# A change to a kernel

A Trainium2 kernel in Tile. Each change is traced through the code before it is run; then its result is given, and at the end why.

## The inputs

From the reference program:

~~~python
D_MODEL = 1024
BATCH = 1
SEQ = 512
DEPTH = 2
MIX_A = D_MODEL // 2
RET_HEADS = 4
RET_HEAD_DIM = (D_MODEL - MIX_A) // RET_HEADS
RET_WIDTH = RET_HEADS * RET_HEAD_DIM
IN_COLS = 2 * MIX_A + 4 * RET_WIDTH
CONV_WIDTH = 31
RET_CHUNK = 128
ROPE_BASE = 10000.0
S5_GROUP = 16
S5_GROUPS = D_MODEL // S5_GROUP
S5_STATE = 64
D_FF = 4 * D_MODEL
N_EVEN = (DEPTH + 1) // 2
N_ODD = DEPTH // 2
EPS = 1e-6
kernel_name = "hybrid_conv_retention_s5_adaln_encoder"
_drawn_inputs = setup_inputs
def setup_inputs(seed: int = 0) -> dict:
    key = jax.random.key(seed)
    ks = jax.random.split(key, 32)
    f32 = jnp.float32
    def nrm(k, shape, scale):
        return jax.random.normal(k, shape, f32) * scale
    P, G, Cg = S5_STATE, S5_GROUPS, S5_GROUP
    return {
        "x": nrm(ks[0], (BATCH, SEQ, D_MODEL), 1.0),
        "c": nrm(ks[1], (BATCH, D_MODEL), 1.0),
        "norm_g": 1.0 + nrm(ks[2], (DEPTH, 2, D_MODEL), 0.05),
        "ada_w": nrm(ks[3], (DEPTH, D_MODEL, 6 * D_MODEL), 0.5 * D_MODEL ** -0.5),
        "ada_b": nrm(ks[4], (DEPTH, 6 * D_MODEL), 0.02),
        "w_in": nrm(ks[5], (N_EVEN, D_MODEL, IN_COLS), D_MODEL ** -0.5),
        "conv_w": nrm(ks[6], (N_EVEN, CONV_WIDTH, MIX_A), CONV_WIDTH ** -0.5),
        "conv_b": nrm(ks[7], (N_EVEN, MIX_A), 0.02),
        "cln_g": 1.0 + nrm(ks[8], (N_EVEN, MIX_A), 0.05),
        "cln_b": nrm(ks[9], (N_EVEN, MIX_A), 0.02),
        "w_out": nrm(ks[10], (N_EVEN, MIX_A + RET_WIDTH, D_MODEL), (MIX_A + RET_WIDTH) ** -0.5),
        "s5_lam_re": -0.5 + nrm(ks[11], (N_ODD, 2, G, P), 0.01),
        "s5_lam_im": math.pi * jnp.arange(P, dtype=f32) + nrm(ks[12], (N_ODD, 2, G, P), 0.01),
        "s5_log_step": jax.random.uniform(ks[13], (N_ODD, 2, G), f32,
                                          math.log(1e-3), math.log(1e-1)),
        "s5_b_re": nrm(ks[14], (N_ODD, 2, G, P, Cg), (2 * Cg) ** -0.5),
        "s5_b_im": nrm(ks[15], (N_ODD, 2, G, P, Cg), (2 * Cg) ** -0.5),
        "s5_c_re": nrm(ks[16], (N_ODD, 2, G, Cg, P), 0.5),
        "s5_c_im": nrm(ks[17], (N_ODD, 2, G, Cg, P), 0.5),
        "s5_d": nrm(ks[18], (N_ODD, D_MODEL), 1.0),
        "w_glu_a": nrm(ks[19], (N_ODD, D_MODEL, D_MODEL), D_MODEL ** -0.5),
        "w_glu_b": nrm(ks[20], (N_ODD, D_MODEL, D_MODEL), D_MODEL ** -0.5),
        "w_fc1": nrm(ks[21], (DEPTH, D_MODEL, D_FF), D_MODEL ** -0.5),
        "w_fc2": nrm(ks[22], (DEPTH, D_FF, D_MODEL), D_FF ** -0.5),
        "norm_f": 1.0 + nrm(ks[23], (D_MODEL,), 0.05),
    }
def setup_inputs(seed=0):
    import zlib
    import numpy as np
    out = dict(_drawn_inputs(seed))
    spreads = {}
    factors = {'conv_b': 8.0,
     'cln_g': 7.474,
     'cln_b': 27.933,
     's5_lam_re': 200.0,
     's5_lam_im': 27.128,
     's5_log_step': 37.392,
     's5_b_re': 37.008,
     's5_b_im': 36.624,
     's5_c_re': 35.352,
     's5_c_im': 36.2}
    for name, (base, spread) in spreads.items():
        noise = np.random.default_rng([zlib.crc32(name.encode()), seed]).standard_normal(out[name].shape)
        drawn = base * np.exp(spread * noise) if base else spread * noise
        out[name] = jnp.asarray(drawn.astype(out[name].dtype))
    for name, factor in factors.items():
        out[name] = (out[name] * factor).astype(out[name].dtype)
    return out
~~~

## The kernel

This version passes the check below. Parts that the changes do not touch are left out, as marked.

~~~python
import math
import numpy as np
import concourse.bacc as bacc
import concourse.bass as bass
import concourse.tile as tile
from concourse import mybir
from contextlib import ExitStack
from concourse.bass_utils import run_bass_kernel_spmd as _run
F32 = mybir.dt.float32
F32R = mybir.dt.float32r
I32 = mybir.dt.int32
AF = mybir.ActivationFunctionType
ALU = mybir.AluOpType
MUL, ADD, SUB = ALU.mult, ALU.add, ALU.subtract
P = 128
S = 512
D = 1024
NT = D // P
FF = 4096
HEADS = 4
TAPS = 31
G = 64
L = 8
NK = S // L
EPS = 1e-6
def _units(w):
    k, m = w.shape
    v = w.reshape(k // 1024, 8, P, m // P, P)
    return np.ascontiguousarray(v.transpose(3, 0, 2, 1, 4)).reshape(m // P, k // 1024, P, 1024)
# ... lines 30 to 48 left out
def _layout(i):
# ... lines 50 to 78 left out
    o["bt"] = np.tile(bt.transpose(1, 0, 2, 3), (1, 8, 1, 1))
# ... lines 80 to 84 left out
def _fit(fn, lo, hi, deg):
    x = np.cos(np.pi * (np.arange(400) + 0.5) / 400) * (hi - lo) / 2 + (hi + lo) / 2
    return np.polynomial.Chebyshev.fit(x, fn(x), deg, domain=[lo, hi]).convert(
        kind=np.polynomial.Polynomial).coef
class Kern:
    def __init__(self, tc, a):
        self.tc, self.nc, self.a = tc, tc.nc, a
        self.bg = []
        self.debt = 0.0
        self.fill = []
        self.pin = False
        self.stack = ExitStack()
    def step(self, us):
        self.debt += us
        while self.debt > 0 and self.bg:
            try:
                c = next(self.bg[0])
                self.debt -= c
                self.spent = getattr(self, 'spent', 0) + c
            except StopIteration:
                self.bg.pop(0)
        if not self.bg:
            self.debt = 0.0
    def drain(self, until=None):
        while self.bg and (until is None or until in self.bg):
            self.step(1.0)
    def psum(self):
        return self.pp.tile([P, 512], F32, name="ps", tag="ps")
    def work(self, shape=(P, 512), dt=F32):
        return self.wk.tile(list(shape), dt, name="wk", tag="wk")
    def mm(self, out, lhsT, rhs, start=True, stop=True, **kw):
        i = self.nc.tensor.matmul(out, lhsT=lhsT, rhs=rhs, start=start, stop=stop, **kw)
        if self.pin:
            self.tc.keep_in_program_order(i)
        return i
    def load(self, out, src):
        self.tc.keep_in_program_order(self.nc.sync.dma_start(out, src))
    def load_unit(self, src):
        raw = self.raw.tile([P, 1024], F32, name="raw", tag="raw")
        self.load(raw, src)
        return raw
    def split_unit(self, raw):
        nc = self.nc
        hi = self.wh.tile([P, 1024], F32R, name="wh", tag="wh")
        lo = self.wl.tile([P, 1024], F32R, name="wl", tag="wl")
        nc.scalar.copy(hi, raw)
        nc.vector.tensor_tensor(lo, raw, hi.bitcast(F32), SUB)
        return hi, lo
    def unit(self, src):
        return self.split_unit(self.load_unit(src))
    def mm3(self, ps, w, k, x, first, last):
        hi, lo = w[0][:, k * P:(k + 1) * P], w[1][:, k * P:(k + 1) * P]
        self.mm(ps, hi, x[0], first, False)
        self.mm(ps, hi, x[1], False, False)
        self.mm(ps, lo, x[0], False, last)
    def gemm(self, srcs, xs, done, group=1, korder=range(8), pace=0.0):
# ... lines 141 to 143 left out
        while m < len(srcs):
            g = gs[min(gi, len(gs) - 1)]
            gi += 1
            part = srcs[m:m + g]
            ws = [self.unit(s) for s in part]
            pss = [self.psum() for _ in part]
            ks = list(korder)
            for n, k in enumerate(ks):
                for w, ps in zip(ws, pss):
                    self.mm3(ps, w, k, xs[k], n == 0, n == len(ks) - 1)
            for j, ps in enumerate(pss):
# ... lines 155 to 157 left out
    def split(self, src, dst=None, tag=("hh", "hl")):
        nc = self.nc
        hi = self.hp.tile([P, 512], F32R, name=tag[0], tag=tag[0])
        lo = self.hp.tile([P, 512], F32R, name=tag[1], tag=tag[1])
        nc.scalar.copy(hi, src)
        nc.vector.tensor_tensor(lo, src, hi.bitcast(F32), SUB)
        return hi, lo
    def col_sums(self, ps, col, tiles):
        for b in range(4):
            for n, t in enumerate(tiles):
                self.mm(ps[:, col + b:col + b + 1], t[:, b * P:(b + 1) * P], self.one,
                        n == 0, n == len(tiles) - 1)
    def rsqrt(self, ps, n, scale):
        nc = self.nc
        v = self.sm.tile([P, 16], F32, name="rv", tag="rv")[:, :n]
        r = self.sm.tile([P, 16], F32, name="rr", tag="rr")[:, :n]
        t = self.sm.tile([P, 16], F32, name="rt", tag="rt")[:, :n]
# ... lines 175 to 182 left out
    def bcast(self, ps, v):
        for b in range(4):
            self.mm(ps[:, b * P:(b + 1) * P], v[:, b:b + 1].broadcast_to([P, P]), self.ident)
    def add_sq(self, i, t):
        nc = self.nc
        if i == 0:
            self.ssq = self.acc.tile([P, 512], F32, name="ssq", tag="ssq")
            nc.scalar.activation(self.ssq, t, AF.Square)
        else:
            sq = self.work()
            nc.scalar.activation(sq, t, AF.Square)
            nc.vector.tensor_tensor(self.ssq, self.ssq, sq, ADD)
    def rstd(self):
        fill, self.fill = self.fill, []
        done = []
        if fill:
            done.append(self.ada_mm(fill[0]))
        ps = self.psum()
        self.col_sums(ps, 0, [self.ssq])
        r = self.rsqrt(ps, 4, 1.0 / D)
        if fill:
            done.append(self.ada_mm(fill[1]))
        pb = self.psum()
        self.bcast(pb, r)
        for d in done:
            self.ada_end(*d)
        return pb
    def norm_tile(self, i, pb, gs, sh, f32=False):
        nc = self.nc
        t = self.work()
        nc.vector.scalar_tensor_tensor(t, self.x[i], gs[:, i:i + 1], pb, MUL, MUL)
        if f32:
            h = self.work()
            nc.scalar.activation(h, t, AF.Identity, bias=sh[:, i:i + 1])
            return h
        hi = self.hp.tile([P, 512], F32R, name="hh", tag="hh")
        lo = self.hp.tile([P, 512], F32R, name="hl", tag="hl")
        nc.scalar.activation(hi, t, AF.Identity, bias=sh[:, i:i + 1])
        nc.vector.scalar_tensor_tensor(lo, t, sh[:, i:i + 1], hi.bitcast(F32), ADD, SUB)
        return hi, lo
    def ada_load(self, l, n):
        return [self.load_unit(self.a["adn"][l, n, h]) for h in range(2)]
    def ada_mm(self, blk):
        l, n, raws = blk
        ps = self.psum()
        for h in range(2):
            for g in range(4):
                self.mm(ps[32 * g:32 * g + 32, 0:256], self.cT[:, 4 * h + g:4 * h + g + 1].broadcast_to([P, 32]),
                        raws[h][:, g * 256:(g + 1) * 256], h == 0, h == 1, tile_position=(0, 32 * g))
        row = self.sm.tile([P, 256], F32, name="adr", tag="adr", bufs=3)
        self.nc.scalar.copy(row, ps[:, 0:256])
        return l, n, ps, row
    def ada_end(self, l, n, ps, row):
        nc = self.nc
        for j in range(2):
            self.mm(ps[:, j:j + 1], row[:, j * P:(j + 1) * P], self.sel)
        q = l * 48 + 2 * n
        i = nc.vector.tensor_tensor(self.mod[:, q:q + 2], ps[:, 0:2], self.adab[:, q:q + 2], ADD)
        if self.pin:
            self.tc.keep_in_program_order(i)
        w, c = n // 4, 2 * (n % 4)
        if w in (1, 4):
            c += (2 * l + (w == 4)) * NT
            nc.vector.scalar_tensor_tensor(self.gs[:, c:c + 2], self.mod[:, q:q + 2], 1.0,
                                           self.ng[:, c:c + 2], ADD, MUL)
    def ada(self, blk):
        self.ada_end(*self.ada_mm(blk))
    def ada_bg(self, l, ns):
        for n in ns:
            blk = (l, n, self.ada_load(l, n))
            yield 0.0
            self.ada(blk)
            yield 0.2
    def ada_fill(self, l, n):
        self.fill = [(l, n + i, self.ada_load(l, n + i)) for i in range(2)]
    def modc(self, l, w):
        return self.mod[:, l * 48 + w * 8:l * 48 + w * 8 + 8]
    def gsc(self, l, w):
        return self.gs[:, (2 * l + w) * NT:(2 * l + w + 1) * NT]
    def mixer0(self):
        nc, tc, a = self.nc, self.tc, self.a
        with tc.tile_pool(name="mx", bufs=1) as mx:
            cvw = mx.tile([P, 4 * TAPS], F32, name="cvw")
            cvp = mx.tile([P, 12], F32, name="cvp")
# ... lines 267 to 271 left out
            def ld(n):
                return [(0, n, self.ada_load(0, n)), (0, n + 4, self.ada_load(0, n + 4))]
            cur = ld(0)
            pb = self.rstd()
            hs = []
            for n in range(4):
                for blk in cur:
                    self.ada(blk)
                for i in (2 * n, 2 * n + 1):
                    hs.append(self.norm_tile(i, pb, self.gsc(0, 0), self.modc(0, 0)))
                if n == 0:
                    ws = [self.unit(s) for s in order[:4]]
                    pss = [self.psum() for _ in ws]
                if n < 3:
                    cur = ld(n + 1)
                for k in (2 * n, 2 * n + 1):
                    for w, ps in zip(ws, pss):
                        self.mm3(ps, w, k, hs[k], k == 0, k == 7)
            del cur
            self.load(cvw, a["cvw"])
            self.load(cvp, a["cvp"])
            mx2 = self.stack.enter_context(tc.tile_pool(name="mx2", bufs=1))
            rope = mx2.tile([P, 2, S], F32, name="rope")
            acc = [None] * 4
            sig = {}
            def conv(i, ap):
                ac = mx.tile([P, S], F32, name=f"cacc{i}", tag=f"cacc{i}")
                acc[i] = ac
                nc.scalar.activation(ac, ap[:, 0:S], AF.Identity, bias=cvp[:, i:i + 1],
                                     scale=cvw[:, i * TAPS:i * TAPS + 1])
                for t in range(1, TAPS):
                    nc.vector.scalar_tensor_tensor(ac, ap[:, t:t + S], cvw[:, i * TAPS + t:i * TAPS + t + 1],
                                                   ac, MUL, ADD)
                    yield 0.66
            def av_done(m, ps):
                i = m // 2
                if m % 2 == 0:
                    sg = self.work()
                    nc.scalar.activation(sg, ps, AF.Sigmoid)
                    sig[i] = sg
                    return
                ap = mx.tile([P, S + 30], F32, name="apad", tag="apad", bufs=2)
                nc.gpsimd.memset(ap[:, 0:15], 0.0)
                nc.gpsimd.memset(ap[:, S + 15:S + 30], 0.0)
                nc.vector.tensor_tensor(ap[:, 15:S + 15], ps, sig[i], MUL)
                self.bg.append(conv(i, ap))
            self.bg2 = self.ada_bg(0, list(range(8, 22)))
            def bg2():
                next(self.bg2, None)
            for m, ps in enumerate(pss):
                av_done(m, ps)
            self.gemm(order[4:], hs, lambda m, ps: (av_done(m + 4, ps), bg2()), pace=3.2)
            self.load(rope, a["k_rope"])
            qk = {}
            def rope_done(which):
                def f(m, ps):
                    t1 = self.work()
                    t2 = self.work()
                    sw = self.work()
                    nc.scalar.copy(sw[0:64], ps[64:128])
                    nc.scalar.copy(sw[64:128], ps[0:64])
                    nc.vector.tensor_tensor(t1, ps, rope[:, 0, :], MUL)
                    nc.vector.tensor_tensor(t2, sw, rope[:, 1, :], MUL)
                    r = mx2.tile([P, S], F32, name=f"{which}{m}", tag=f"{which}{m}")
                    nc.vector.tensor_tensor(r, t1, t2, ADD)
                    qk[which, m] = r
                    bg2()
                return f
            self.gemm([a["w_qk"][i, 0] for i in range(4)], hs, rope_done("q"), pace=2.6)
            self.gemm([a["w_qk"][4 + i, 0] for i in range(4)], hs, rope_done("k"), pace=2.6)
            vps = [self.psum() for _ in range(4)]
            for u in range(4):
                hi, lo = self.unit(a["w_v"][u])
                for kk in range(2):
                    k = 2 * u + kk
                    for t in range(4):
                        hh, hl = hs[k][0][:, t * P:(t + 1) * P], hs[k][1][:, t * P:(t + 1) * P]
                        wh, wl = hi[:, kk * 512:(kk + 1) * 512], lo[:, kk * 512:(kk + 1) * 512]
                        self.mm(vps[t], hh, wh, k == 0, False)
                        self.mm(vps[t], hh, wl, False, False)
                        self.mm(vps[t], hl, wh, False, k == 7)
                self.step(3.8)
                bg2()
            vt = []
            for t in range(4):
                v = mx2.tile([P, S], F32, name=f"v{t}", tag=f"v{t}")
                nc.scalar.copy(v, vps[t])
                vt.append(v)
            gt = {}
            def g_done(m, ps):
                sg = self.work()
                nc.scalar.activation(sg, ps, AF.Sigmoid)
                g = mx2.tile([P, S], F32, name=f"g{m}", tag=f"g{m}")
                nc.vector.tensor_tensor(g, ps, sg, MUL)
                gt[m] = g
            def load_dec(h):
                dec = mx2.tile([P, 896], F32, name="dec", tag="dec", bufs=3)
                self.load(dec, a["k_dec"][:, h, :])
                return dec
            decs = [load_dec(0), load_dec(1)]
# ... lines 372 to 374 left out
            def scores(h):
                pm[h] = []
                dec = decs.pop(0)
                if h < 2:
                    decs.append(load_dec(h + 2))
                for j in range(4):
                    ps = self.psum()
                    self.mm(ps, qk["k", h][:, j * P:(j + 1) * P], qk["q", h])
                    t = mx2.tile([P, S], F32, name="pm", tag="pm", bufs=6)
                    nc.vector.tensor_tensor(t, ps, dec[:, (3 - j) * P:(3 - j) * P + S], MUL)
                    pm[h].append(t)
            def values(h):
                rp = self.psum()
                for j in range(4):
                    self.mm(rp, vt[j][:, h * P:(h + 1) * P], pm[h][j], j == 0, j == 3)
                sq = self.work()
                nc.scalar.activation(sq, rp, AF.Square)
                nc.vector.tensor_tensor(gt[h], rp, gt[h], MUL)
                self.col_sums(stat, 4 * h, [sq])
            def gate_unit(m):
                self.gemm([a["w_g"][m, 0]], hs, lambda _, ps: g_done(m, ps), pace=2.0)
            as_ = []
            def ln_mean():
                pm_ = self.psum()
                for i in range(4):
                    self.mm(pm_, self.mean.broadcast_to([P, P]), acc[i], i == 0, i == 3)
                sqs = []
                for i in range(4):
                    nc.vector.tensor_tensor(acc[i], acc[i], pm_, SUB)
                    self.add_sq(i, acc[i])
            def ln_norm():
                ps = self.psum()
                self.col_sums(ps, 0, [self.ssq])
                r = self.rsqrt(ps, 4, 1.0 / 512)
                pb = self.psum()
                self.bcast(pb, r)
                for i in range(4):
                    nc.vector.scalar_tensor_tensor(acc[i], acc[i], cvp[:, 4 + i:5 + i], pb, MUL, MUL)
                    sg = self.work()
                    nc.scalar.activation(sg, acc[i], AF.Sigmoid, bias=cvp[:, 8 + i:9 + i])
                    nc.vector.scalar_tensor_tensor(acc[i], acc[i], cvp[:, 8 + i:9 + i], sg, ADD, MUL)
                    as_.append(self.split(acc[i]))
            scores(0)
            for h in range(HEADS):
# ... lines 419 to 431 left out
            for h in range(HEADS):
                pb = self.psum()
                self.bcast(pb, r[:, 4 * h:4 * h + 4])
                nc.vector.tensor_tensor(gt[h], gt[h], pb, MUL)
                rs.append(self.split(gt[h]))
            gate = self.modc(0, 2)
            def o_done(m, ps):
                xn = self.xp.tile([P, S], F32, name="x", tag="x")
                nc.vector.scalar_tensor_tensor(
                    xn.rearrange("p (j k) -> p k j", j=L), ps.rearrange("p (k j) -> p k j", j=L),
                    gate[:, m:m + 1], self.x[m].rearrange("p (k j) -> p k j", j=L), MUL, ADD)
                self.x[m] = xn
                self.add_sq(m, xn)
                bg2()
                if m == 4:
                    for _ in self.bg2:
                        pass
                    self.ada_fill(0, 22)
            self.gemm([a["w_out"][m, 0] for m in range(8)], as_ + rs, o_done, group=[4, 1])
            self.stack.pop_all().close()
    def mlp(self, l, pace=0.0, each=lambda n: None):
        nc, a = self.nc, self.a
        pb = self.rstd()
        hs = [self.norm_tile(i, pb, self.gsc(l, 1), self.modc(l, 3)) for i in range(8)]
        gate = self.modc(l, 5)
        for q in range(4):
            fs = []
            def f_done(m, ps):
                r = self.work()
                nc.scalar.activation(r, ps, AF.Relu)
                f = self.work()
                nc.scalar.activation(f, r, AF.Square)
                hi = self.fp.tile([P, 512], F32R, name="fh", tag="fh")
                lo = self.fp.tile([P, 512], F32R, name="fl", tag="fl")
                nc.scalar.copy(hi, f)
                nc.vector.tensor_tensor(lo, f, hi.bitcast(F32), SUB)
                fs.append((hi, lo))
                each(16 * q + m)
            self.gemm([a[f"fc1_{l}"][q * 8 + m, 0] for m in range(8)], hs, f_done,
                      group=[4, 1] if q == 0 else 1, pace=pace)
            def o_done(m, ps):
                nc.vector.scalar_tensor_tensor(self.x[m], ps, gate[:, m:m + 1], self.x[m], MUL, ADD)
                if q == 3:
                    self.add_sq(m, self.x[m])
                each(16 * q + 8 + m)
                if q == 3 and m == 5 and l == 0:
                    self.ada_fill(1, 10)
            self.gemm([a[f"fc2_{l}"][m, q] for m in range(8)], fs, o_done, pace=pace)
    def ops(self):
        V = self.nc.vector
        cost = [0.0]
        def charge(o):
            n = 1
            for d in o.shape[1:]:
                n *= d
            cost[0] += 0.07 + n / 960.0
        def take():
            c, cost[0] = cost[0], 0.0
            return c
        def tt(o, x, y, op=MUL):
            V.tensor_tensor(o, x, y, op)
            charge(o)
        def ts(o, x, s1, s2=None, op0=MUL, op1=None):
            V.tensor_scalar(o, x, s1, s2, op0, op1 if op1 is not None else (ADD if s2 is not None else ALU.bypass))
            charge(o)
        def stt(o, x, s, y, op0, op1):
            V.scalar_tensor_tensor(o, x, s, y, op0, op1)
            charge(o)
        def cp(o, x):
            V.tensor_copy(o, x)
            charge(o)
        def cmul(orr, oi, ar, ai, br, bi, t1, t2):
            tt(t1, ar, br)
            tt(t2, ai, bi)
            tt(orr, t1, t2, SUB)
            tt(t1, ar, bi)
            tt(t2, ai, br)
            tt(oi, t1, t2, ADD)
        return tt, ts, stt, cp, cmul, take
    def s5_powers(self, w1, w2, fr, fi, wo):
        nc, tc, a = self.nc, self.tc, self.a
        V = nc.vector
        tt, ts, stt, cp, cmul, take = self.ops()
        cnt = [0]
        def small():
            cnt[0] += 1
            return pa.tile([P, G], F32, name=f"s{cnt[0]}", tag=f"s{cnt[0]}")
        def wide():
            return pa.tile([P, 512], F32, name="wd", tag="wd", bufs=4)
        with tc.tile_pool(name="pa", bufs=1) as pa:
            t1, t2, t3, t4, t5 = (small() for _ in range(5))
            lr, li, dt, ph = small(), small(), small(), small()
            sgn = pa.tile([P, 1], F32, name="sgn")
            ki = pa.tile([P, G], I32, name="ki")
# ... lines 526 to 531 left out
            MAGIC = 12582912.0
# ... lines 533 to 565 left out
            def parts(v, bits):
                res = []
                for _ in range(3):
                    e = math.floor(math.log2(abs(v)))
                    q = 2.0 ** (e - bits + 1)
                    p = math.floor(v / q) * q
                    res.append(p)
                    v -= p
                return res + [v]
# ... lines 575 to 581 left out
            tt(t1, ph, ph)
            z = lambda y: np.sqrt(np.maximum(y, 0))
            hi2 = (math.pi * 1.0005) ** 2
            scoef = _fit(lambda y: np.sinc(z(y) / np.pi), 0.0, hi2, 8)
            ccoef = _fit(lambda y: np.cos(z(y)), 0.0, hi2, 9)
            for o, cf in ((si, scoef), (co, ccoef)):
                n = len(cf) - 1
# ... lines 589 to 596 left out
            pr = pa.tile([P, 9, G], F32, name="pr")
            pi = pa.tile([P, 9, G], F32, name="pi")
# ... lines 599 to 631 left out
            def unit(r, i):
                tt(t1, r, r)
                tt(t2, i, i)
                tt(t1, t1, t2, ADD)
                ts(t1, t1, -0.5, 1.5, MUL, ADD)
                tt(r, r, t1)
                tt(i, i, t1)
            def square(r, i):
                tt(t1, r, r)
                tt(t2, i, i)
                stt(i, i, 2.0, r, MUL, MUL)
                tt(r, t1, t2, SUB)
# ... lines 644 to 654 left out
            lo_r = pa.tile([P, G, 8], F32, name="lor")
            lo_i = pa.tile([P, G, 8], F32, name="loi")
            up_r = pa.tile([P, G, 8], F32, name="upr")
            up_i = pa.tile([P, G, 8], F32, name="upi")
# ... lines 659 to 682 left out
            for src in (fpr, fpi):
                t = wide().rearrange("p (g m) -> p g m", m=8)
                cp(t[0:64], src[0:64].rearrange("p m g -> p g m")[:, :, ::-1])
                cp(t[64:128], src[64:128].rearrange("p m g -> p g m"))
                win.append(t)
                yield take()
            for r in range(2):
# ... lines 690 to 699 left out
            B = 8
            for b in range(G // B):
                gsl = slice(b * B, (b + 1) * B)
                tb = [wide(), wide()]
                v4 = lambda t: t.rearrange("p (g u l) -> p g u l", g=B, u=8)
                ur = up_r[:, gsl].rearrange("p g (u o) -> p g u o", o=1).broadcast_to([P, B, 8, 8])
                ui = up_i[:, gsl].rearrange("p g (u o) -> p g u o", o=1).broadcast_to([P, B, 8, 8])
# ... lines 707 to 712 left out
    def s5_matrices(self, pl):
        nc, tc, a = self.nc, self.tc, self.a
        tt, ts, stt, cp, cmul, take = self.ops()
        def put(o, i):
            tc.keep_in_program_order(nc.gpsimd.dma_start(o, i))
        w1 = pl.tile([P, 512], F32, name="w1")
        w2 = pl.tile([P, 512], F32, name="w2")
        fri = pl.tile([P, 2, G], F32, name="fri")
        wori = pl.tile([P, 2, G, 8], F32, name="wori")
# ... lines 722 to 724 left out
        B = 8
        with tc.tile_pool(name="pb", bufs=1) as pb_:
            def tl(n, shape, bufs=2):
                return pb_.tile([P] + shape, F32, name=n, tag=n, bufs=bufs)
            def load(h):
                gh = slice(h * 4, h * 4 + 4)
                pb = tl("pb", [2, 512])
                bt = tl("bt", [2, 512])
                for r in range(2):
                    put(pb[:, r, :], self.d_pw[r:r + 1, :, gh, :].rearrange(
                        "o j g q -> j o (g q)").broadcast_to([8, 16, 512]))
                put(bt, a["bt"][h])
                return pb, bt
            def load_bc(b):
                bc = tl("bc", [4, B, 16])
                dk = pb_.tile([16, B, 16], F32, name="dk", tag="dk", bufs=2)
                put(bc.rearrange("p r g c -> p r (g c)"), a["bc"][b])
                put(dk.rearrange("p g c -> p (g c)"), a["dsk"][b])
                return bc, dk
            def windows(q):
                gq = slice(q * 16, (q + 1) * 16)
                kr = self.d_kr[4 * q:4 * q + 4].rearrange("b (g d c) q -> d c (b g) q", g=4, d=2)
                dt_ = self.d_t[:, gq].rearrange("(j c) g q -> j c g q", j=L)
                def join():
                    put(self.d_kk[:, gq, 0:112], kr[1, :, :, 0:112])
                    put(self.d_kk[:, gq, 112:240], kr[0])
                def row(j):
                    return lambda: put(dt_[j], self.d_kk[:, gq, (7 - j) * 16:(7 - j) * 16 + P])
                return [lambda: None, lambda: None, join, lambda: None] + [row(j) for j in range(L)]
            def next_late():
                if late:
                    late.pop(0)()
            late = []
            bc_next = load_bc(0)
            nxt = load(0)
            yield 2.0
            for b in range(G // B):
# ... lines 762 to 776 left out
                for s in range(2):
# ... lines 778 to 780 left out
                    e = tl("eb", [4, 2, P])
                    v4 = lambda t: t.rearrange("p (g i c) -> p g i c", g=4, i=8)
                    ve = lambda t: t.rearrange("p g (i c) -> p g i c", i=8)
                    crb = bc[:, 0, hg].rearrange("p g (o c) -> p g o c", o=1).broadcast_to([P, 4, 8, 16])
                    cib = bc[:, 1, hg].rearrange("p g (o c) -> p g o c", o=1).broadcast_to([P, 4, 8, 16])
                    wrb = wo[0][:, gh].rearrange("p g (i o) -> p g i o", o=1).broadcast_to([P, 4, 8, 16])
                    wib = wo[1][:, gh].rearrange("p g (i o) -> p g i o", o=1).broadcast_to([P, 4, 8, 16])
                    g2 = lambda t: t.rearrange("p (g q) -> p g q", g=4)
                    tt(v4(w1), crb, wrb)
                    tt(v4(w2), cib, wib)
# ... lines 791 to 794 left out
                    tt(v4(w2), cib, wrb)
                    stt(e[:, :, 1], g2(w1), -1.0, g2(w2), MUL, SUB)
                    yield take()
                    put(self.d_e[:, gh], e)
                    next_late()
                    ps = self.psum()
                    for n in range(4):
                        o = ps[32 * n:32 * n + 32, 0:P]
                        at = dict(tile_position=(0, 32 * n))
                        for r in range(2):
                            nc.tensor.matmul(o, lhsT=bp[r][:, s * 4 + n, :], rhs=e[:, n, r, :], start=r == 0,
                                             stop=False, **at)
                        o = ps[32 * n:32 * n + 16, 0:16]
                        for r in range(2):
                            nc.tensor.matmul(o, lhsT=bp[r][:, s * 4 + n, 16:32], rhs=e[:, n, r, 112:128], start=False,
                                             stop=False, **at)
                        nc.tensor.matmul(o, lhsT=self.ident[0:16, 0:16], rhs=dk[:, s * 4 + n, :], start=False,
                                         stop=True, **at)
                    kk = tl("kk", [P])
                    nc.scalar.copy(kk, ps[:, 0:P])
                    put(self.d_kr[b * 2 + s], kk)
                    pb, bt = nxt
                    h = b * 2 + s + 1
                    nxt = load(h) if h < 16 else None
                    next_late()
                    wi = tl("eb", [4, 2, P])
                    tt(w1, pb[:, 0], bt[:, 0])
                    tt(w2, pb[:, 1], bt[:, 1])
                    yield take()
                    tt(wi[:, :, 0], g2(w1), g2(w2), SUB)
                    tt(w1, pb[:, 0], bt[:, 1])
                    yield take()
                    tt(w2, pb[:, 1], bt[:, 0])
                    tt(wi[:, :, 1], g2(w1), g2(w2), ADD)
                    put(self.d_wi[:, gh], wi)
                    next_late()
                    yield take()
                if b % 2:
                    late += windows(b // 2)
            for f in late:
                f()
                yield 1.0
    def s5(self):
        nc, tc, a = self.nc, self.tc, self.a
        B = 8
        N = B * 66
        tiles = dict(bufs=1, reuse_waits="tile")
        def pin(i):
            return tc.keep_in_program_order(i)
        def tt(*args):
            pin(nc.vector.tensor_tensor(*args))
        with tc.tile_pool(name="s5", **tiles) as sp:
            mats = {}
            def load(b, *names):
                if b > 7:
                    return
                gsl = slice(b * B, (b + 1) * B)
                for n in names:
                    shape, src = {"wi": ([P, B, 2, P], self.d_wi[:, gsl]), "cs": ([P, 2, B * NK], self.d_tab[b]),
                                  "tt": ([P, B, P], self.d_t[:, gsl]), "e": ([P, B, 2, P], self.d_e[:, gsl])}[n]
                    t = sp.tile(shape, F32, name=n, tag=n, bufs=2)
                    self.load(t, src)
                    mats[n, b] = t
            load(0, "wi", "cs", "tt")
            load(1, "wi")
            load(0, "e")
            srcs = []
            for m in range(8):
                srcs += [a["w_gb"][m, 0], a["w_ga"][m, 0]]
            U = 4
            raws = [self.load_unit(s) for s in srcs[:U]]
            sr = sp.tile([P, 2, B, 66], F32, name="sr")
            nc.gpsimd.memset(sr, 0.0)
            dcys = []
            for n in range(2):
                d = sp.tile([P, B, 66], F32, name=f"dcy{n}")
                nc.gpsimd.memset(d, 0.0)
                dcys.append(d)
            def decays(b):
                d = dcys[b % 2]
                m = self.m8[:, b * B:(b + 1) * B].rearrange("p (g o) -> p g o", o=1)
                pin(nc.scalar.copy(d[0:64, :, 1:66], m[0:64].broadcast_to([64, B, 65])))
                pin(nc.scalar.copy(d[64:128, :, 0:65], m[64:128].broadcast_to([64, B, 65])))
            def turn(out, src):
                n = src.shape[0]
                i = nc.tensor.transpose(out, src, self.ident[0:n, 0:n])
                if self.pin:
                    pin(i)
            hs, us, mid_u = [], [], {}
            def turn_u(i):
                ps = self.psum()
                for j in range(4):
                    turn(ps[:, j * P:(j + 1) * P], hs[i][:, j * P:(j + 1) * P])
                t = sp.tile([64, B, 4, 2, 16], F32, name="tu", tag="tu")
                for q in range(2):
                    pin(nc.scalar.copy(t[:, :, :, q], ps[64 * q:64 * q + 64].rearrange("p (j g c) -> p g j c", g=B, j=4)))
                mid_u[i] = t.rearrange("p g j q c -> p g (j q c)")
            def turn_u2(i):
                t = mid_u.pop(i)
                ps = self.psum()
                for g in range(B):
                    turn(ps[:, g * NK:(g + 1) * NK], t[:, g])
                u = self.hp.tile([P, B, NK], F32, name="hl", tag="hl")
                pin(nc.scalar.copy(u, ps.rearrange("p (g k) -> p g k", g=B)))
                us.append(u)
            pb = self.rstd()
            for i in range(8):
                t = self.work()
                nc.vector.scalar_tensor_tensor(t, self.x[i], self.gsc(1, 0)[:, i:i + 1], pb, MUL, MUL)
                h = self.hp.tile([P, 512], F32, name="hh", tag="hh")
                nc.scalar.activation(h, t, AF.Identity, bias=self.modc(1, 0)[:, i:i + 1])
                hs.append(h)
                if i == 1:
                    ws = [self.split_unit(r) for r in raws]
                    adas = [(1, n, self.ada_load(1, n)) for n in (12, 13, 14)]
                if i == 4:
                    decays(0)
            load(1, "cs")
            for i in range(2):
                turn_u(i)
                turn_u2(i)
            p3 = lambda q: q.rearrange("p (g k) -> p g k", g=B)
            def inputs(b):
                wi = mats.pop(("wi", b))
                sps = [self.psum(), self.psum()]
                for r in range(2):
                    for g in range(B):
                        for h in (slice(0, 64), slice(64, P)):
                            self.mm(sps[r][h, g * NK:(g + 1) * NK], wi[:, g, r, h], us[b][:, g, :],
                                    tile_position=(0, h.start))
                return sps
            def scan(b, sps, mid):
                cs = mats.pop(("cs", b)).rearrange("p r (g k) -> p r g k", g=B)
                cc, ss = cs[:, 0], cs[:, 1]
                for r in range(2):
                    w1, w2 = self.work(), self.work()
                    tt(p3(w1), p3(sps[r]), cc, MUL)
                    tt(p3(w2), p3(sps[1 - r]), ss, MUL)
                    tt(sr[:, r, :, 1:65], p3(w1), p3(w2), ADD if r == 0 else SUB)
                xs = []
                dl = dcys[b % 2].rearrange("p g k -> p (g k)")
                for r in range(2):
                    xt = sp.tile([P, 2 + N], F32, name="xt", tag=f"xt{r}", bufs=1)
                    fl = sr[:, r].rearrange("p g k -> p (g k)")
                    pin(nc.vector.tensor_tensor_scan(xt[0:64, 2:N + 2], dl[0:64], fl[0:64], 0.0, MUL, ADD))
                    pin(nc.vector.tensor_tensor_scan(xt[64:128, 0:N][:, ::-1], dl[64:128][:, ::-1],
                                                     fl[64:128][:, ::-1], 0.0, MUL, ADD))
                    xs.append(xt[:, 2:N + 2].rearrange("p (g k) -> p g k", g=B)[:, :, 0:64])
                mid()
                hx = []
                for r in range(2):
                    w1, w2 = self.work(), self.work()
                    tt(p3(w1), xs[r], cc, MUL)
                    tt(p3(w2), xs[1 - r], ss, MUL)
                    o = sp.tile([P, B, NK], F32, name="hx", tag=f"hx{r}", bufs=1)
                    tt(o, p3(w1), p3(w2), SUB if r == 0 else ADD)
                    hx.append(o)
                return hx
            zs, yt = [], {}
            def outputs(b, hx):
                t, e = mats.pop(("tt", b)), mats.pop(("e", b))
                yp = self.psum()
                for n in range(4):
                    for x, w in ((us[b], t), (hx[0], e[:, :, 0]), (hx[1], e[:, :, 1])):
                        for half in range(2):
                            g = 4 * half + n
                            self.mm(yp[64 * half:64 * half + 64, n * P:(n + 1) * P], x[:, g, :], w[:, g, :],
                                    x is us[b], x is hx[1], tile_position=(0, 64 * half))
                zy = sp.tile([64, L, 2, 4, 16], F32, name="zy", tag="zy")
                for q in range(2):
                    pin(nc.scalar.activation(zy[:, :, q].rearrange("p i g c -> p g i c"),
                                             yp[64 * q:64 * q + 64].rearrange("p (g i c) -> p g i c", g=4, i=L),
                                             AF.Gelu_apprx_tanh))
                yt[b] = zy.rearrange("p i q g c -> p i (q g c)")
            def turn_z(b):
                zy = yt.pop(b)
                ps = self.psum()
                for i in range(L):
                    turn(ps[:, i * NK:(i + 1) * NK], zy[:, i])
                hi = self.hp.tile([P, 512], F32R, name="hh", tag="hh")
                pin(nc.scalar.copy(hi, ps))
                zs.append((hi, ps))
            def low(b):
                hi, ps = zs[b]
                lo = self.hp.tile([P, 512], F32R, name="hl", tag="hl")
                tt(lo, ps, hi.bitcast(F32), SUB)
                zs[b] = (hi, lo)
            gate = self.modc(1, 2)
            keep = {}
            def done(n, ps):
                m = n // 2
                if n % 2 == 0:
                    sg = self.work()
                    nc.scalar.activation(sg, ps, AF.Sigmoid)
                    keep[m] = sg
                    return
                t = self.work()
                nc.vector.tensor_tensor(t, ps, keep.pop(m), MUL)
                nc.vector.scalar_tensor_tensor(self.x[m], t, gate[:, m:m + 1], self.x[m], MUL, ADD)
                self.add_sq(m, self.x[m])
            pss = []
            def glu(b, ws, pss):
                for w, ps in zip(ws, pss):
                    self.mm3(ps, w, b, zs[b], b == 0, b == 7)
            sps = inputs(0)
            self.pin = True
            load(2, "wi")
            load(1, "tt", "e")
            for b in range(8):
                cur = sps
                if b + 2 < 8:
                    turn_u(b + 2)
                if b >= 1:
                    turn_z(b - 1)
                if b == 0:
                    adas = [self.ada_mm(blk) for blk in adas]
                if b == 1:
                    for m in adas:
                        self.ada_end(*m)
                    del adas
                hx = scan(b, cur, lambda: b >= 1 and low(b - 1))
                if b + 1 < 8:
                    decays(b + 1)
                    sps = inputs(b + 1)
                load(b + 3, "wi")
                load(b + 2, "cs")
                if b >= 1:
                    load(b + 1, "tt", "e")
                if b + 2 < 8:
                    turn_u2(b + 2)
                if b == 4:
                    raws = [self.load_unit(s) for s in srcs[U:U + 3]]
                if b >= 1:
                    if not pss:
                        pss = [self.psum() for _ in ws]
                    glu(b - 1, ws, pss)
                outputs(b, hx)
            self.pin = False
            turn_z(7)
            low(7)
        self.pin = False
        self.bg.append(self.ada_bg(1, list(range(15, 22))))
        with tc.tile_pool(name="wx", **tiles) as wx:
            w2, p2 = [], []
            for n, raw in enumerate(raws):
                hi = wx.tile([P, 1024], F32R, name=f"wxh{n}")
                lo = wx.tile([P, 1024], F32R, name=f"wxl{n}")
                nc.scalar.copy(hi, raw)
                nc.vector.tensor_tensor(lo, raw, hi.bitcast(F32), SUB)
                w2.append((hi, lo))
            p2 = [self.psum() for _ in w2]
            for b in range(7):
                glu(b, w2, p2)
            glu(7, ws, pss)
            glu(7, w2, p2)
            for n, ps in enumerate(pss + p2):
                done(n, ps)
            k = U + len(w2)
            self.gemm(srcs[k:14], zs, lambda n, ps: done(n + k, ps), pace=0.25)
            self.drain()
            self.ada_fill(1, 22)
            self.gemm(srcs[14:], zs, lambda n, ps: done(n + 14, ps))
    def run(self, out):
        nc, tc, a = self.nc, self.tc, self.a
        PS, DR = bass.MemoryType.PSUM, bass.MemoryType.DRAM
        with tc.tile_pool(name="cst", bufs=1) as cst, \
                tc.tile_pool(name="xp", bufs=10) as self.xp, \
                tc.tile_pool(name="hp", bufs=8) as self.hp, \
                tc.tile_pool(name="raw", bufs=7) as self.raw, \
                tc.tile_pool(name="wh", bufs=4) as self.wh, \
                tc.tile_pool(name="wl", bufs=4) as self.wl, \
                tc.tile_pool(name="wk", bufs=8) as self.wk, \
                tc.tile_pool(name="acc", bufs=1) as self.acc, \
                tc.tile_pool(name="sm", bufs=2) as self.sm, \
                tc.tile_pool(name="dr", bufs=1, space=DR) as dr, \
                tc.tile_pool(name="pp", bufs=8, space=PS) as self.pp:
            def ct(name, shape):
                return cst.tile(shape, F32, name=name)
            self.one = ct("one", [P, 1])
            self.sel = ct("sel", [P, 1])
            self.mean = ct("mean", [P, 1])
            nc.gpsimd.memset(self.mean, 1.0 / 512)
            nc.gpsimd.memset(self.one, 1.0)
            nc.gpsimd.memset(self.sel, 0.0)
            for g in range(4):
                nc.gpsimd.memset(self.sel[32 * g:32 * g + 1], 1.0)
            self.cT = ct("cT", [P, NT])
            cs = ct("cs", [P, NT])
            nc.sync.dma_start(self.cT, a["cT"])
            nc.scalar.activation(cs, self.cT, AF.Sigmoid)
            nc.vector.tensor_tensor(self.cT, self.cT, cs, MUL)
            self.x = []
            for i in range(8):
                x = self.xp.tile([P, S], F32, name="x", tag="x")
                nc.sync.dma_start(x, a["x"][i])
                self.x.append(x)
            self.ident = ct("ident", [P, P])
            self.ng = ct("ng", [P, 32])
            self.nf = ct("nf", [P, NT])
            self.adab = ct("adab", [P, 96])
            self.mod = ct("mod", [P, 96])
            self.gs = ct("gs", [P, 32])
            self.m8 = ct("m8", [P, G])
            nc.sync.dma_start(self.ident, a["k_id"])
            nc.sync.dma_start(self.ng, a["ng"])
            nc.sync.dma_start(self.adab, a["adab"])
            nc.sync.dma_start(self.nf, a["nf"])
            self.d_tab = dr.tile([8, P, 2, 512], F32, name="d_tab")
            self.d_pw = dr.tile([2, 8, G, P], F32, name="d_pw")
            self.d_e = dr.tile([P, G, 2, P], F32, name="d_e")
            self.d_wi = dr.tile([P, G, 2, P], F32, name="d_wi")
            self.d_kr = dr.tile([16, P, P], F32, name="d_kr")
            self.d_t = dr.tile([P, G, P], F32, name="d_t")
            self.d_kk = dr.tile([16, G, 240], F32, name="d_kk")
            self.mixer0()
            with tc.tile_pool(name="fp", bufs=8, side="right") as self.fp, tc.tile_pool(name="pl", bufs=1) as pl:
                self.bg.append(self.s5_matrices(pl))
                ada = self.ada_bg(1, list(range(10)))
                self.mlp(0, 3.4, lambda n: n % 6 >= 4 and next(ada, None))
                for _ in ada:
                    pass
                print("left", len(self.bg), self.debt)
                s0 = self.spent
                self.drain()
                print("spent", s0, self.spent)
            self.s5()
            with tc.tile_pool(name="fp", bufs=8, side="right") as self.fp:
                self.mlp(1)
            pb = self.rstd()
            for i in range(8):
                o = self.work()
                nc.vector.scalar_tensor_tensor(o, self.x[i], self.nf[:, i:i + 1], pb, MUL, MUL)
                (nc.sync if i % 2 else nc.scalar).dma_start(out[i], o)
def build(body, arrays, out_shape, out_name="out"):
    nc = bacc.Bacc("TRN2", target_bir_lowering=False, num_devices=1)
    args = {n: nc.dram_tensor(n, v.shape, mybir.dt.from_np(v.dtype), kind="ExternalInput").ap()
            for n, v in arrays.items()}
    out = nc.dram_tensor(out_name, out_shape, F32, kind="ExternalOutput").ap()
    with tile.TileContext(nc, schedule_with_timeline_sim=True) as tc:
        body(tc, args, out)
    r = _run(nc, [arrays], core_ids=[0])
    return r.results[0][out_name]
def kernel(**inputs):
    arrays = _layout(inputs)
    o = build(lambda tc, a, out: Kern(tc, a).run(out), arrays, (NT, P, S))
    o = o.reshape(D, L, NK).transpose(2, 1, 0).reshape(1, S, D)
    return np.ascontiguousarray(o)
~~~

## The check

Each version is built for the chip and then run in the instruction-level simulator with its race detector on. The run must end, and the outputs must be finite and agree with the reference within bounds. A version can fail by a data race, a semaphore race, a deadlock, NaN or inf, wrong values, a read of memory that it has not written, or a refusal by the build. The simulator fills memory that was never written with NaN and refuses most reads of bytes that still belong to an earlier tile. Tile gives a tile its slot at its first write; tiles of one tag take their slots in the order in which the code first writes them, while other ready work may be reordered; a deadlock over slots is found when the kernel is built.

## Change 1, to the kernel above

~~~diff
--- before.py
+++ after.py
@@ -897,22 +897,6 @@
                 u = self.hp.tile([P, B, NK], F32, name="hl", tag="hl")
                 pin(nc.scalar.copy(u, ps.rearrange("p (g k) -> p g k", g=B)))
                 us.append(u)
-            pb = self.rstd()
-            for i in range(8):
-                t = self.work()
-                nc.vector.scalar_tensor_tensor(t, self.x[i], self.gsc(1, 0)[:, i:i + 1], pb, MUL, MUL)
-                h = self.hp.tile([P, 512], F32, name="hh", tag="hh")
-                nc.scalar.activation(h, t, AF.Identity, bias=self.modc(1, 0)[:, i:i + 1])
-                hs.append(h)
-                if i == 1:
-                    ws = [self.split_unit(r) for r in raws]
-                    adas = [(1, n, self.ada_load(1, n)) for n in (12, 13, 14)]
-                if i == 4:
-                    decays(0)
-            load(1, "cs")
-            for i in range(2):
-                turn_u(i)
-                turn_u2(i)
             p3 = lambda q: q.rearrange("p (g k) -> p g k", g=B)
             def inputs(b):
                 wi = mats.pop(("wi", b))
@@ -996,7 +980,24 @@
             def glu(b, ws, pss):
                 for w, ps in zip(ws, pss):
                     self.mm3(ps, w, b, zs[b], b == 0, b == 7)
-            sps = inputs(0)
+            decays(0)
+            pb = self.rstd()
+            nc.scalar.activation(self.work()[:, 0:1], self.one, AF.Gelu_apprx_tanh)
+            for i in range(8):
+                t = self.work()
+                nc.vector.scalar_tensor_tensor(t, self.x[i], self.gsc(1, 0)[:, i:i + 1], pb, MUL, MUL)
+                h = self.hp.tile([P, 512], F32, name="hh", tag="hh")
+                nc.scalar.activation(h, t, AF.Identity, bias=self.modc(1, 0)[:, i:i + 1])
+                hs.append(h)
+                if i < 2:
+                    turn_u(i)
+                    turn_u2(i)
+                if i == 0:
+                    sps = inputs(0)
+                if i == 1:
+                    ws = [self.split_unit(r) for r in raws]
+                    adas = [(1, n, self.ada_load(1, n)) for n in (12, 13, 14)]
+            load(1, "cs")
             self.pin = True
             load(2, "wi")
             load(1, "tt", "e")
@@ -1008,10 +1009,6 @@
                     turn_z(b - 1)
                 if b == 0:
                     adas = [self.ada_mm(blk) for blk in adas]
-                if b == 1:
-                    for m in adas:
-                        self.ada_end(*m)
-                    del adas
                 hx = scan(b, cur, lambda: b >= 1 and low(b - 1))
                 if b + 1 < 8:
                     decays(b + 1)
@@ -1028,6 +1025,10 @@
                     if not pss:
                         pss = [self.psum() for _ in ws]
                     glu(b - 1, ws, pss)
+                if b == 1:
+                    for m in adas:
+                        self.ada_end(*m)
+                    del adas
                 outputs(b, hx)
             self.pin = False
             turn_z(7)
~~~

### Trace

1. The diff, hunk by hunk.
 - Hunk 1 removes the norm loop of `s5`, with `pb = self.rstd()`, `decays(0)` at i == 4, `load(1, "cs")` and the first two `turn_u`/`turn_u2` calls. Among the tags: wk, hh, hl, tu, ps.
 - Hunk 2 puts that block after `glu`. `decays(0)` now comes first, a one-column Gelu into a fresh `wk` tile is added, `turn_u(i); turn_u2(i)` run inside the loop for i < 2, and `inputs(0)` runs at i == 0.
 - Hunk 3 removes the three `ada_end` calls that came before `scan` at b == 1.
 - Hunk 4 puts them after `glu(b - 1, ws, pss)` and before `outputs(b, hx)`. They touch the three `ps` tiles of `ada_mm`, the `adr` rows, and `mod`/`gs`.

2. Names in hunk 2. `inputs`, `scan`, `outputs`, `glu` and `p3` are defined above the moved block. `hs`, `us` and `mid_u` are made before `turn_u`. `sps` is bound at i == 0, before the main loop reads `cur = sps`. `ws` and `adas` are bound at i == 1. Every name exists before its first read.

3. `decays(0)` earlier. It writes `dcys[0]` columns 1:66 for the lower half and 0:65 for the upper half. The gpsimd memset of `dcys[0]` precedes it in the code on the same tracked tile. `self.m8` comes from the `s5_matrices` generator, whose lines are partly left out; `self.drain()` exhausts that generator before `self.s5()`, so its writers still precede this read. The earlier placement does not change which code precedes `s5`.

4. The added Gelu. Output `self.work()[:, 0:1]` is [128, 1] SBUF and input `self.one` is [128, 1], set to 1.0 in `run`. This is legal for ScalarE. Nobody reads the output, so the unwritten 511 columns do no harm, and the tile's only accessor is this instruction, so its slot comes back. The Trainium skill, under "ScalarE: Activation LUTs", says that a missing function in the active set gives garbage, but that a back-end pass places a load before every activation that needs one. Gelu followed by Identity therefore costs time only.

5. Moved transposes and `inputs(0)`. At i == 0, `hs[0]` is written, `turn_u(0)` reads it, `turn_u2(0)` writes `us[0]` (hl), and `inputs(0)` reads `us[0]` and `mats["wi", 0]`, loaded by `load(0, "wi", "cs", "tt")`. PSUM: `pb` holds 1, `sps(0)` holds 2 and a transpose takes 1 at a time, so 4 of 8. The hh tag sees `hs[0..7]`, eight slots, as the code order was before. `tu` has one slot, freed by the eight transposes of `turn_u2`. The `raw` loads keep the order of adas 12 to 14 and then `cs`; the four old `raws` are released by `split_unit` at i == 1, which precedes the six new ones. This part closes.

6. Is `ada_end` at its new place too late for its readers? Blocks 12, 13 and 14 write `mod` at q = 48 + 24, 26 and 28, columns 72 to 77: w = 3, the shift of the second norm, read by `mlp(1)`. `self.gs` is touched only for w in (1, 4). `gate = self.modc(1, 2)` covers columns 64 to 71 and is untouched. The data readers come much later, so values are safe.

7. PSUM slots held by the moved call. `ada_mm` does `ps = self.psum()` and returns `l, n, ps, row`; `ada_end` then writes `ps[:, j:j + 1]` and reads `ps[:, 0:2]`. The tile therefore stays live from `ada_mm` to the VectorE add of `ada_end`. Three such tiles exist. The pool is `bufs=8`, one tag `ps`. Counting in program order:
 - b = 0: `sps(0)` 2; `turn_u(2)` takes 1 and returns it; three `ada_mm` make 5. `scan(0)` frees `sps(0)`, leaving 3. `inputs(1)` makes at most 7, 5 once `scan(0)` has read. `turn_u2(2)` and `yp` are transient.
 - b = 1: adas 3 and `sps(1)` 2 make 5; `turn_u(3)` is transient; `turn_z(0)` holds 1 until `low(0)`, called as `mid()` in `scan(1)`. After `scan(1)` only the adas' 3 remain. `inputs(2)` takes 2, making 5. `turn_u2(3)` takes 1 and returns it through its ScalarE copy.
 - Then `pss = [self.psum() for _ in ws]`, with `U = 4` and so four `ws`. `glu(0)` first-writes `pss[0]`, `pss[1]` and `pss[2]`: 6, 7, 8. `pss[3]` is the ninth.

8. Can anything free a slot for `pss[3]`? The live tiles are 3 adas, 2 `sps(2)` and 3 `pss`.
 - An adas tile is freed after the `ada_end` matmuls and add. Those matmuls go through `self.mm`, and `self.pin` is True, so `keep_in_program_order(i)` puts them behind `glu(0)`'s matmuls, including the one that writes `pss[3]`.
 - `sps(2)` is freed by `scan(2)`, whose first reads are `tt(...)`, each pinned on VectorE. `ada_end` also pins its add (`if self.pin: self.tc.keep_in_program_order(i)`), and it precedes `scan(2)`. That add needs the `ada_end` matmuls, which wait behind `pss[3]`.
 - `pss[0..2]` are accumulated until `glu(7, ws, pss)` and read by `done` after the loop.
 No holder can release before the ninth tile is written.

9. Is the count off because an earlier tile could go later? `inputs(2)` is written in the code before `glu(0)`, and its matmuls are pinned, so it takes its two slots first. The tag order gives the same result, so reordering unpinned work cannot help.

10. Cross-check with the code before the change. There `ada_end` ran before `scan(1)`, so the same point held 2 `sps(2)` + 4 `pss` = 6, and `yp`, `turn_u` and `turn_z` fitted in the remaining two. The old place was exactly what returned the three banks, so 9 against 8 agrees with the old version passing.

11. The `adr` rows are `bufs=3` for three blocks, and no fourth `ada_mm` falls between, so they close.

12. Weighing. The early transposes, `inputs(0)`, the extra Gelu and the later `mod` writes close. The moved `ada_end` makes nine PSUM tiles live in a pool of eight, and the pinned TensorE and VectorE orders close a cycle through `pss[3]`. This does not depend on timing and should surface while the kernel is scheduled at build, as a deadlock over slots, before any value is computed.

Verdict before the run: it deadlocks (chance of passing: 3 in 100).

### Result

The version deadlocked.

~~~text
DeadlockException: Deadlock detected!
Tile ps_6512 (needed by I-6522, InstMatmult from kernel.py::116) is waiting for a slot of tag 'ps' (without tag= or offset=, a tile's tag is its name) of pool 'pp' (bufs=8); all of that tag's slots are held by ps_6265, ps_6276, ps_6287, ps_6456, ps_6457, ps_6509, ps_6510, ps_6511.
Tile wi_6647 (needed by I-6648, InstDMACopy from kernel.py::121) is waiting for a slot of tag 'wi' (without tag= or offset=, a tile's tag is its name) of pool 's5' (bufs=2); all of that tag's slots are held by wi_6362, wi_6490.
If the tiles on a line above must be live at the same time, raise bufs= for their tag or give some of them another tag.
  line 1140, in kernel: o = build(lambda tc, a, out: Kern(tc, a).run(out), arrays, (NT, P, S))
  line 1134, in build: with tile.TileContext(nc, schedule_with_timeline_sim=True) as tc:
~~~

## Trying a fix

Steps 7 and 8 found it: ps_6512 is pss[3]. The holders are three ada_mm tiles (6265, 6276, 6287), sps(2) (6456, 6457) and pss[0..2] (6509 to 6511). Retiring the ada tiles before glu(0), yet after scan(1), frees three slots and keeps the change's delay.

~~~diff
--- before.py
+++ after.py
@@ -1022,12 +1022,12 @@
                 if b == 4:
                     raws = [self.load_unit(s) for s in srcs[U:U + 3]]
+                if b == 1:
+                    for m in adas:
+                        self.ada_end(*m)
+                    del adas
                 if b >= 1:
                     if not pss:
                         pss = [self.psum() for _ in ws]
                     glu(b - 1, ws, pss)
-                if b == 1:
-                    for m in adas:
-                        self.ada_end(*m)
-                    del adas
                 outputs(b, hx)
             self.pin = False
~~~

The pinned `ada_end` matmuls now precede `glu(0)`, and their adds follow `scan(1)`, so neither waits on `pss`. Before them, three ada tiles, `sps(2)` and one transient of `turn_u2(3)` make six. Afterwards `sps(2)`, four `pss` and `yp` make seven of eight. The wait of wi_6647 comes after `glu(0)` in the code and should go with it. The residual risk is a fault in the moved norm loop that the deadlock hid. Chance of passing: 90 in 100.

The patched version passed the check.

The run confirms that calling `ada_end` ahead of `glu(0)` cures the slot deadlock, and no hidden fault showed; the patched version was not run on a chip. The try's "keeps the change's delay" is too broad: the calls still follow `scan(1)` and `inputs(2)`, but the delay past the first `glu` is given up. Another place to mend is directly after `scan(1)`, before `inputs(2)`, which no run tested.

## Why change 1 failed

A slot of tag `ps` returns only after its tile's last use, and a last use that a pinned order puts behind a write waiting for a slot of that tag can never come if no other holder can release. It applies here through the eight slots of the pool, through `keep_in_program_order` in `mm` and `ada_end`, and through the pinned `tt` of `scan`, which puts the reads of `sps(2)` behind the adds of `ada_end`. Before the change, `ada_end` preceded `scan(1)`, so no use that frees its three banks waited for a write to `pss`.

On a chip. The build stops while the instructions are being ordered, so no program exists and nothing reaches a chip.

The trace in hindsight. The verdict before the run was right and by the true cause. Steps 7 and 8 decided it: the count of held tiles, and the two pinned orders that stop the release of the ada tiles and of `sps(2)`, while `pss[0..2]` stay held until `glu(7)` and `done`. Step 1 lists `gs` among what the moved calls touch; for blocks 12 to 14 they write `mod` and not `gs`, as step 6 works out. Step 3 leaned on left-out lines for who writes `self.m8`. The patched version keeps the early transposes, `inputs(0)`, the added Gelu and the early `decays(0)`, and passed with them together, so the doubts about them are settled for the simulator. The trace did not mention the `wi` wait, which follows from the same stall.

To carry over. When a call that frees tiles of a tag moves later in a program-ordered stretch, recount the live tiles of that tag at each first write between the old and the new place. Where they exceed the slots, check whether at least one holder can reach its last use without waiting, through pinned order or data, for that write; if none can, the build deadlocks.
